# A change to a kernel

A Trainium2 kernel in Tile. Each change is traced through the code before it is run; then its result is given, and at the end why.

## The inputs

From the reference program:

~~~python
D_MODEL = 1024
BATCH = 1
SEQ = 256
DEPTH = 2
HEAD_DIM = 64
A_WIDTH = D_MODEL // 2
A_HEADS = A_WIDTH // HEAD_DIM
DILATED_BRANCHES = ((128, 1), (512, 4), (2048, 16))
BLOCK = 128
B_WIDTH = D_MODEL // 2
B_GROUPS = 4
B_GROUP_CH = B_WIDTH // B_GROUPS
CHUNK = 128
C_WIDTH = D_MODEL // 2
CONV_WIDTH = 31
D_WIDTH = D_MODEL // 2
D_HEADS = D_WIDTH // HEAD_DIM
N_BUCKETS = 32
MAX_DISTANCE = 2048
N_GROUPS = 4
EXPERTS_PER_GROUP = 4
N_EXPERTS = N_GROUPS * EXPERTS_PER_GROUP
EXPERT_TOP_K = 2
D_EXPERT = D_MODEL // 2
EPS = 1e-6
NEG = -1e30
N_EVEN = (DEPTH + 1) // 2
N_ODD = DEPTH // 2
DEPTH_2 = 1
GRID_W = 64
D_A = D_MODEL
A_BLOCKS = 16
A_BW = D_A // A_BLOCKS
CONV_W = 4
RG_C = 8.0
N_HEADS = 16
D_B = N_HEADS * HEAD_DIM
WIN_R = 8
WIN_C = 16
IN_SPLITS = (D_A, D_A, D_B, D_B, D_B, D_B, D_MODEL, D_MODEL)
IN_COLS = sum(IN_SPLITS)
_drawn_inputs = setup_inputs
def setup_inputs(seed=0):
    out = dict(first_inputs(seed))
    for name, value in second_inputs(seed + 1).items():
        if name != "x":
            out[name + "_2"] = value
    return out
def setup_inputs(seed=0):
    import zlib
    import numpy as np
    out = dict(_drawn_inputs(seed))
    spreads = {}
    factors = {'ev_gmlp_ln_g': 3.842,
     'ev_gmlp_ln_b': 8.0,
     'ev_b_s': 2.827,
     'od_b_dw': 7.937,
     'od_conv_ln_g': 2.678,
     'od_conv_ln_b': 8.0,
     'moe_b_group': 8.0,
     'moe_b_router': 8.0,
     'g_pre_2': 3.391,
     'b_r_f_2': 50.764,
     'b_i_f_2': 29.635,
     'b_r_b_2': 59.419,
     'b_i_b_2': 29.833,
     'rpb_2': 8.0,
     'g_final_2': 8.53,
     'conv_b_2': 4.234}
    for name, (base, spread) in spreads.items():
        noise = np.random.default_rng([zlib.crc32(name.encode()), seed]).standard_normal(out[name].shape)
        drawn = base * np.exp(spread * noise) if base else spread * noise
        out[name] = __import__('jax').numpy.asarray(drawn.astype(out[name].dtype))
    for name, factor in factors.items():
        out[name] = (out[name] * factor).astype(out[name].dtype)
    return out
~~~

## The kernel

This version passes the check below. Parts that the changes do not touch are left out, as marked.

~~~python
import math
from contextlib import ExitStack
import numpy as np
import concourse.bass as bass
import concourse.tile as tile
from concourse import mybir
from concourse._compat import with_exitstack
F32 = mybir.dt.float32
F32R = mybir.dt.float32r
BF = mybir.dt.bfloat16
I32 = mybir.dt.int32
AF = mybir.ActivationFunctionType
OP = mybir.AluOpType
AX = mybir.AxisListType
PSUM = bass.MemoryType.PSUM
P = 128
D = 1024
NT = 256
KD = D // P
EPS = 1e-6
NEG = -1e30
RING = 10
RING2 = 4
def _t5_bucket(dist):
    d = np.maximum(dist, 1).astype(np.float32)
    large = 16 + (np.log(d / 16) / np.log(2048 / 16) * 16).astype(np.int32)
    return np.where(dist < 16, dist, np.minimum(large, 31)).astype(np.int32)
def _ada(w):
    n = w.shape[1] // 256
    return w.reshape(KD, P, n, 256).transpose(2, 1, 0, 3)
def _ws(w):
    k, n = w.shape[0] // P, w.shape[1] // 256
    return w.reshape(k, P, n, 2, P).transpose(2, 1, 3, 0, 4)
def _ts(w):
    n = w.shape[1] // 512
    return w.reshape(2, 4, P, n, 512).transpose(3, 0, 2, 1, 4).reshape(2 * n, P, 4, 512)
def _col(v):
    return v.reshape(-1, P).T
COLS = {}
# ... lines 40 to 47 left out
NCOLS = _at
def _layout(i):
    A = {}
# ... lines 51 to 108 left out
def model(ctx: ExitStack, tc: tile.TileContext, A, out, stop=None):
    nc = tc.nc
    V, S, T, G = nc.vector, nc.scalar, nc.tensor, nc.gpsimd
    cst = ctx.enter_context(tc.tile_pool(name="cst", bufs=1))
    ringp = ctx.enter_context(tc.tile_pool(name="ring", bufs=RING2))
    ps = ctx.enter_context(tc.tile_pool(name="ps", bufs=2, space=PSUM))
    def bank(tag, name, shape=(P, 512), dt=F32):
        return ps.tile(list(shape), dt, name=name, tag=tag)
    plan, tiles = [], {}
    state = {"loaded": 0, "taken": 0, "freed": 0, "small": 0, "rings": ([], [])}
    def flat(ap):
        return ap.rearrange("p a b -> p (a b)") if len(ap.shape) == 3 else (
            ap.rearrange("p a b c -> p (a b c)") if len(ap.shape) == 4 else ap)
    def load():
        while state["loaded"] < len(plan):
            j = state["loaded"]
            small = j >= state["small"] or j % RING < RING2
            mine, n = state["rings"][small], RING2 if small else RING - RING2
            if len(mine) >= n and mine[-n] >= state["freed"]:
                break
            mine.append(j)
            w = (ringp if small else ringb).tile([P, 2048], F32, name="ring", tag="ring")
            nc.sync.dma_start(w, flat(plan[j]))
            tiles[j] = w
            state["loaded"] += 1
    def take():
        w = tiles.pop(state["taken"])
        state["taken"] += 1
        return w
    def free(n=1):
        state["freed"] += n
        load()
    def moe_plan(l):
        return [A[f"moe{l}"][e, t] for e in range(16) for t in range(6)]
    def some(n, a, b):
        return [A[n][t] for t in range(a, b)]
    plan += some("ada0", 0, 8) + some("ev_q", 0, 2) + some("ev_v", 0, 2) + some("ev_q", 2, 6) + some("ev_v", 2, 4)
    plan += some("ada0", 8, 24) + some("ev_o", 0, 4) + moe_plan(0)
    plan += some("ada1", 0, 8) + some("od_q", 0, 8) + some("od_v", 0, 2)
    plan += some("ada1", 8, 24) + some("od_o", 0, 4) + moe_plan(1)
    state["small"] = len(plan)
    plan += some("ada2", 0, 8) + some("b2_x", 0, 12) + some("b2_z", 0, 8) + some("b2_v", 0, 4)
    plan += some("b2_z", 8, 16) + some("ada2", 8, 12) + some("b2_z", 16, 24) + some("b2_o", 0, 4)
    cols = cst.tile([P, NCOLS], F32, name="cols")
    nc.sync.dma_start(cols, A["cols"])
    def col(n, k=None):
        a, w = COLS[n]
        return cols[:, a:a + w] if k is None else cols[:, a + k:a + k + 1]
    x = cst.tile([P, 2, D], F32, name="x")
    for t in range(2):
        nc.sync.dma_start(x[:, t], A["x"][t * P:(t + 1) * P])
    jp = cst.tile([P, P], F32, name="jp")
    G.iota(jp, pattern=[[1, P]], base=0, channel_multiplier=-1, allow_small_or_imprecise_dtypes=True)
    ident = cst.tile([P, P], F32, name="ident")
    V.tensor_scalar(ident, jp, 0.0, None, op0=OP.is_equal)
    eps = cst.tile([P, 1], F32, name="eps")
    V.memset(eps, EPS)
    ssq = cst.tile([P, 2, 2], F32, name="ssq")
    sel = cst.tile([P, P], F32, name="sel")
    V.memset(sel, 0.0)
    for j in range(4):
        V.memset(sel[32 * j:32 * j + 1, :], 1.0)
    identr = cst.tile([P, P], F32R, name="identr")
    V.tensor_copy(identr, ident)
    identb = cst.tile([P, P], BF, name="identb")
    V.tensor_copy(identb, ident)
    tri = cst.tile([P, P], BF, name="tri")
    V.tensor_scalar(tri, jp, 0.0, None, op0=OP.is_gt)
    onesb = cst.tile([P, P], BF, name="onesb")
    V.memset(onesb, 1.0)
    iota64 = cst.tile([P, 64], F32, name="iota64")
    G.iota(iota64, pattern=[[1, 64]], base=1, channel_multiplier=0, allow_small_or_imprecise_dtypes=True)
    slot = cst.tile([P, 1], F32, name="slot")
    for h in range(2):
        G.iota(slot[64 * h:64 * h + 64], pattern=[[0, 1]], base=1, channel_multiplier=1, allow_small_or_imprecise_dtypes=True)
    w4 = cst.tile([P, 4], F32, name="w4")
    G.iota(w4, pattern=[[-1, 4]], base=4, channel_multiplier=0, allow_small_or_imprecise_dtypes=True)
    par = cst.tile([P, 2, 4], F32, name="par")
    V.memset(par, 0.0)
    for i in range(2):
        V.memset(par[0:64, i, 2 * i:2 * i + 1], 1.0)
        V.memset(par[64:128, i, 2 * i + 1:2 * i + 2], 1.0)
    rbias = cst.tile([P, 2, 20], F32, name="rbias")
    sc_ = cst.tile([P, 16], F32, name="silu_c")
    S.activation(sc_, cols[:, 0:16], AF.Tanh, scale=0.5)
    V.scalar_tensor_tensor(sc_, sc_, 1.0, cols[:, 0:16], op0=OP.add, op1=OP.mult)
    V.tensor_scalar(sc_, sc_, 0.5, None, op0=OP.mult)
    def bcast(dst, src):
        n = dst.shape[0]
        G.dma_start(dst, bass.AP(tensor=src.tensor, offset=src.offset, ap=[[0, n], [1, src.shape[-1]]]))
    wk = ctx.enter_context(tc.tile_pool(name="wk", bufs=2))
    adap = ctx.enter_context(tc.tile_pool(name="ada", bufs=2))
    big = ExitStack()
    ctx.enter_context(big)
    ringb = big.enter_context(tc.tile_pool(name="ringb", bufs=RING - RING2))
    load()
    def ada_tile(ci, dst):
        w = take().rearrange("p (k n) -> p k n", k=KD)
        p = bank("A", "ada")
        for k in range(KD):
            j = k % 4
            T.matmul(p[32 * j:32 * j + 32, :256], sc_[:, 8 * ci + k:8 * ci + k + 1].to_broadcast([P, 32]),
                     w[:, k], start=k < 4, stop=k >= 4)
        S.activation(dst, p[:, :256], AF.Copy)
        free()
    def ada_cols(ci, n, dst):
        for t in range(n // 2):
            e = adap.tile([P, 512], F32, name="e", tag="e")
            ada_tile(ci, e[:, :256])
            for c in range(2):
                T.matmul(dst[:, 2 * t + c:2 * t + c + 1], e[:, c * P:c * P + P], sel[:, 0:1], start=True, stop=True)
    def ada_ab(ci, bsh, bsc, g, a, b):
        p = bank("B", "adac")
        ada_cols(ci, 8, p[:, 0:8])
        V.tensor_tensor(b, p[:, 0:8], col(bsh), op=OP.add)
        p = bank("B", "adac")
        ada_cols(ci, 8, p[:, 0:8])
        V.tensor_tensor(a, p[:, 0:8], col(bsc), op=OP.add)
        V.scalar_tensor_tensor(a, a, 1.0, col(g), op0=OP.add, op1=OP.mult)
    def ada_row(ci, row):
        for h in range(2):
            e = adap.tile([P, 512], F32, name="e", tag="e")
            ada_tile(ci, e[:, :256])
            ada_tile(ci, e[:, 256:])
            p = bank("B", "adar")
            T.matmul(p, sel, e, start=True, stop=True)
            V.tensor_tensor(row[:, h * 512:h * 512 + 512], p, row[:, h * 512:h * 512 + 512], op=OP.add)
    def ada_dup(ci, row):
        p = bank("B", "adar")
        for h in range(2):
            e = adap.tile([P, 512], F32, name="e", tag="e")
            ada_tile(ci, e[:, :256])
            ada_tile(ci, e[:, 256:])
            T.matmul(p[64 * h:64 * h + 64], sel[:, :64], e, start=True, stop=True)
        V.tensor_tensor(row, p, row, op=OP.add)
    mod = {}
    for n in ("a1_0", "b1_0", "a2_0", "b2_0", "a1_1", "b1_1", "a2_1", "b2_1", "a_2", "b_2"):
        mod[n] = cst.tile([P, 8], F32, name=n)
    g1row = cst.tile([P, D], F32, name="g1row")
    g2dup = cst.tile([P, 512], F32, name="g2dup")
    pools = {}
    def split(w):
        h = pools["hl"].tile([P, 1024], F32R, name="wh", tag="wh")
        l = pools["hl"].tile([P, 1024], F32R, name="wl", tag="wl")
        S.activation(h, w, AF.Copy)
        V.tensor_tensor(l, w, h.bitcast(F32), op=OP.subtract)
        return h, l
    def proj_ws(xh, xl, evac, yh=None, yl=None):
        w = take()
        for c in range(2):
            if c and yh is not None:
                xh, xl = yh, yl
            h, l = split(w[:, c * 1024:c * 1024 + 1024])
            p = bank("A", "pw")[:, :256]
            for k in range(KD):
                hk, lk = h[:, k * P:k * P + P], l[:, k * P:k * P + P]
                T.matmul(p, hk, xh[:, k], start=k == 0, stop=False)
                T.matmul(p, hk, xl[:, k], start=False, stop=False)
                T.matmul(p, lk, xh[:, k], start=False, stop=k == KD - 1)
            evac(c, p)
        free()
    def proj_ts(xh, xl, evac):
        p = [bank("A", "pt0"), bank("A", "pt1")]
        for kk in range(2):
            w = take()
            for q in range(2):
                h, l = split(w[:, q * 1024:q * 1024 + 1024])
                for c in range(2):
                    k = 4 * kk + 2 * q + c
                    hk, lk = h[:, c * 512:c * 512 + 512], l[:, c * 512:c * 512 + 512]
                    for t in range(2):
                        ts = slice(t * P, t * P + P)
                        T.matmul(p[t], xh[:, k, ts], hk, start=k == 0, stop=False)
                        T.matmul(p[t], xl[:, k, ts], hk, start=False, stop=False)
                        T.matmul(p[t], xh[:, k, ts], lk, start=False, stop=k == KD - 1)
            free()
        for t in range(2):
            evac(t, p[t])
    def rsqrt(dst, src, scale):
        n = list(src.shape)[1:]
        v = wk.tile([P] + n, F32, name="rv")
        i = wk.tile([P] + n, I32, name="ri")
        t = wk.tile([P] + n, F32, name="rt")
        V.tensor_scalar(v, src, scale, EPS, op0=OP.mult, op1=OP.add)
        V.tensor_scalar(i, v.bitcast(I32), 1, None, op0=OP.arith_shift_right)
        V.tensor_scalar(dst.bitcast(I32), i, -1.0, 1597463007.0, op0=OP.mult, op1=OP.add)
        for _ in range(3):
            V.tensor_tensor(t, dst, dst, op=OP.mult)
            V.scalar_tensor_tensor(t, t, -0.5, v, op0=OP.mult, op1=OP.mult)
            V.scalar_tensor_tensor(dst, t, 1.5, dst, op0=OP.add, op1=OP.mult)
    def square(t, hh):
        j = wk.tile([P, 512], F32, name="junk", tag="junk", bufs=1)
        S.activation(j, x[:, t, hh * 512:hh * 512 + 512], AF.Square, accum_out=ssq[:, t, hh:hh + 1])
    def norm_scale():
        ss = wk.tile([P, 2], F32, name="ss")
        rs = wk.tile([P, 2], F32, name="rs")
        V.tensor_tensor(ss, ssq[:, :, 0], ssq[:, :, 1], op=OP.add)
        rsqrt(rs, ss, 1.0 / D)
        return rs
    def norm(t_out):
        rs = norm_scale()
        for t in range(2):
            V.tensor_scalar(t_out[:, t], x[:, t], rs[:, t:t + 1], None, op0=OP.mult)
    def to_hT(tn, a, b, xh, xl):
        for k2 in range(4):
            p = bank("B", "tr")
            for c in range(2):
                for t in range(2):
                    k = 2 * k2 + c
                    T.transpose(p[:, c * 256 + t * P:c * 256 + t * P + P], tn[:, t, k * P:k * P + P], ident)
            for c in range(2):
                k = 2 * k2 + c
                f = wk.tile([P, NT], F32, name="hf")
                V.tensor_scalar(f, p[:, c * 256:c * 256 + 256], a[:, k:k + 1], b[:, k:k + 1], op0=OP.mult, op1=OP.add)
                S.activation(xh[:, k], f, AF.Copy)
                V.tensor_tensor(xl[:, k], f, xh[:, k].bitcast(F32), op=OP.subtract)
    def out_proj(oh, ol):
        for hh in range(2):
            def ev(t, p, hh=hh):
                tmp = wk.tile([P, 512], F32, name="t1")
                cs = slice(hh * 512, hh * 512 + 512)
                V.tensor_tensor(tmp, p, g1row[:, cs], op=OP.mult)
                V.tensor_tensor(x[:, t, cs], x[:, t, cs], tmp, op=OP.add)
                square(t, hh)
            proj_ts(oh, ol, ev)
    bcast(rbias.rearrange("p a b -> p (a b)"), A["rows"][0, 0:40])
    def moe_consts(l):
        a2, b2 = mod[f"a2_{l}"], mod[f"b2_{l}"]
        wr = cst.tile([P, KD, 20], F32, name="wr", tag="wr")
        lb = cst.tile([P, 20], F32, name="lb", tag="lb")
        G.dma_start(wr, A[f"rt{l}"])
        p = bank("A", "rbias")[:, :20]
        for k in range(KD):
            T.matmul(p, b2[:, k:k + 1].to_broadcast([P, P]), wr[:, k], start=k == 0, stop=k == KD - 1)
        V.tensor_tensor(lb, p, rbias[:, l], op=OP.add)
        V.tensor_tensor(wr, wr, a2[:, :, None].to_broadcast([P, KD, 20]), op=OP.mult)
        return wr, lb
    def moe(l, wr, lb):
        a2, b2 = mod[f"a2_{l}"], mod[f"b2_{l}"]
        with tc.tile_pool(name=f"moe{l}", bufs=1) as mp, tc.tile_pool(name=f"moew{l}", bufs=2) as mw:
            sm = lambda shape, n, dt=F32: mp.tile([P] + shape, dt, name=n)
            th = mp.tile([P, 2, D], F32R, name="th")
            tl = mp.tile([P, 2, D], F32R, name="tl")
            xT = mp.tile([P, KD, NT], F32, name="xT")
            for k2 in range(4):
                p = bank("B", "tr")
                for c in range(2):
                    for t in range(2):
                        k = 2 * k2 + c
                        T.transpose(p[:, c * 256 + t * P:c * 256 + t * P + P], x[:, t, k * P:k * P + P], ident)
                dst = xT[:, 2 * k2:2 * k2 + 2].rearrange("p a b -> p (a b)")
                if k2 % 2:
                    S.activation(dst, p, AF.Copy)
                else:
                    V.tensor_copy(dst, p)
            rs = norm_scale()
            lg = sm([2, 20], "lg")
            for t in range(2):
                pl = bank("A", "logits")[:, :20]
                for k in range(KD):
                    T.matmul(pl, xT[:, k, t * P:t * P + P], wr[:, k], start=k == 0, stop=k == KD - 1)
                V.scalar_tensor_tensor(lg[:, t], pl, rs[:, t:t + 1], lb, op0=OP.mult, op1=OP.add)
            w4b = w4[:, None, :].to_broadcast([P, 2, 4])
            def top(vals, n):
                m = sm([2], "m" + n)
                o = sm([2, 4], "o" + n)
                w = sm([2], "w" + n)
                V.tensor_reduce(m, vals, axis=AX.X, op=OP.max)
                V.tensor_tensor(o, vals, m[:, :, None].to_broadcast([P, 2, 4]), op=OP.is_equal)
                V.tensor_tensor(o, o, w4b, op=OP.mult)
                V.tensor_reduce(w, o, axis=AX.X, op=OP.max)
                V.tensor_tensor(o, o, w[:, :, None].to_broadcast([P, 2, 4]), op=OP.is_equal)
                return m, o
            gm, og = top(lg[:, :, 0:4], "g")
            le = sm([2, 4, 4], "le")
            for t in range(2):
                V.tensor_tensor(le[:, t], lg[:, t, 4:].rearrange("p (g e) -> p g e", g=4),
                                og[:, t, :, None].to_broadcast([P, 4, 4]), op=OP.mult)
            el = sm([2, 4], "el")
            V.tensor_reduce(el, le.rearrange("p t g e -> p t e g"), axis=AX.X, op=OP.add)
            m1, o1 = top(el, "1")
            e2 = sm([2, 4], "e2")
            V.scalar_tensor_tensor(e2, o1, -3e38, el, op0=OP.mult, op1=OP.add)
            mm2, o2 = top(e2, "2")
            se = sm([2, 4], "se")
            V.tensor_tensor(se, o1, o2, op=OP.add)
            Mb = sm([2, 16], "Mb", BF)
            for t in range(2):
                V.tensor_tensor(Mb[:, t].rearrange("p (g e) -> p g e", g=4), og[:, t, :, None].to_broadcast([P, 4, 4]),
                                se[:, t, None, :].to_broadcast([P, 4, 4]), op=OP.mult)
            pr = bank("A", "rank")[:, :48].rearrange("p (t n) -> p t n", t=3)
            T.matmul(pr[:, 0], tri, Mb[:, 0], start=True, stop=True)
            T.matmul(pr[:, 1], onesb, Mb[:, 0], start=True, stop=False)
            T.matmul(pr[:, 1], tri, Mb[:, 1], start=False, stop=True)
            T.matmul(pr[:, 2], onesb, Mb[:, 0], start=True, stop=False)
            T.matmul(pr[:, 2], onesb, Mb[:, 1], start=False, stop=True)
            r = sm([2, 16], "r")
            rb = sm([2, 16], "rb", BF)
            V.scalar_tensor_tensor(r, pr[:, 0:2], 1.0, Mb, op0=OP.add, op1=OP.mult)
            xb = sm([16], "xb")
# ... lines 409 to 423 left out
            V.tensor_tensor(ew[:, 1], mm2, m1, op=OP.subtract)
            S.activation(ew[:, 1], ew[:, 1], AF.Exp)
            V.tensor_scalar(ew[:, 0], ew[:, 1], 1.0, None, op0=OP.add)
            V.reciprocal(ew[:, 0], ew[:, 0])
            V.tensor_tensor(ew[:, 0], ew[:, 0], gw, op=OP.mult)
            V.tensor_tensor(ew[:, 1], ew[:, 1], ew[:, 0], op=OP.mult)
            ge = sm([2, 4], "ge")
            gates = sm([2, 16], "gates")
            for t in range(2):
                V.tensor_scalar(ge[:, t], o1[:, t], ew[:, 0, t:t + 1], None, op0=OP.mult)
                V.scalar_tensor_tensor(ge[:, t], o2[:, t], ew[:, 1, t:t + 1], ge[:, t], op0=OP.mult, op1=OP.add)
                V.tensor_tensor(gates[:, t].rearrange("p (g e) -> p g e", g=4), og[:, t, :, None].to_broadcast([P, 4, 4]),
                                ge[:, t, None, :].to_broadcast([P, 4, 4]), op=OP.mult)
            V.tensor_copy(rb, r)
            z = [[bank("C", "z"), bank("C", "z")], [bank("D", "z"), bank("D", "z")]]
            gc = sm([8], "gc")
            def gather(g, dst):
                oh = mw.tile([P, 2, 4, 64], F32R, name="oh")
                for t in range(2):
                    V.tensor_tensor(oh[:, t], iota64[:, None, :].to_broadcast([P, 4, 64]),
                                    r[:, t, 4 * g:4 * g + 4, None].to_broadcast([P, 4, 64]), op=OP.is_equal)
                for k2 in range(4):
                    p = bank("A", "gat")
                    for c in range(2):
                        k = 2 * k2 + c
                        ks = slice(k * P, k * P + P)
                        n = 0
                        for t in range(2):
                            for src in (th, tl):
                                T.matmul(p[:, c * 256:c * 256 + 256], src[:, t, ks], oh[:, t], start=n == 0, stop=n == 3)
                                n += 1
                    for c in range(2):
                        k = 2 * k2 + c
                        if c:
                            S.activation(dst[:, k], p[:, c * 256:c * 256 + 256], AF.Identity, scale=a2[:, k:k + 1], bias=b2[:, k:k + 1])
                        else:
                            V.tensor_scalar(dst[:, k], p[:, c * 256:c * 256 + 256], a2[:, k:k + 1], b2[:, k:k + 1], op0=OP.mult, op1=OP.add)
                pg = bank("B", "pg")[:, :8].rearrange("p (i e) -> p i e", i=2)
                for i in range(2):
                    for t in range(2):
                        T.matmul(pg[:, i], oh[:, t, 2 * i:2 * i + 2].bitcast(F32), gates[:, t, 4 * g:4 * g + 4], start=t == 0, stop=t == 1)
                gs = mw.tile([P, 2, 4], F32, name="gs")
                V.tensor_tensor(gs, pg, par, op=OP.mult)
                V.tensor_reduce(gc[:, 2 * g:2 * g + 2], gs, axis=AX.X, op=OP.add)
            def oht_of(e, off):
                p = bank("B", "oht")[:, :256]
                for t in range(2):
                    T.matmul(p[:, t * P:t * P + P], rb[:, t, e:e + 1].to_broadcast([P, P]), identb, start=True, stop=True)
                o = mw.tile([P, NT], F32R, name="oht")
                V.tensor_scalar(o, p, off, None, op0=OP.is_equal)
                return o
            def hidden(e, w, xg, gate, ht, done=None):
                u0 = 64 * (e % 2)
                us, gs_ = slice(u0, u0 + 64), slice(64 - u0, 128 - u0)
                for hh in range(2):
                    p = bank("A", "gu")[:, :256]
                    wg = w[2 * hh].rearrange("p (k n) -> p k n", k=KD)
                    wu = w[2 * hh + 1].rearrange("p (k n) -> p k n", k=KD)
                    for k in range(KD):
                        T.matmul(p[gs_], xg[:, k], wg[:, k], start=k == 0, stop=k == KD - 1)
                        T.matmul(p[us], xg[:, k], wu[:, k], start=k == 0, stop=k == KD - 1)
                    if done:
                        done(2)
                    hs = mw.tile([P, 256], F32, name="hs")
                    hd = mw.tile([P, 256], F32, name="hd")
                    S.activation(hs[us], p[gs_], AF.Silu)
                    V.scalar_tensor_tensor(hd[us], hs[us], gate, p[us], op0=OP.mult, op1=OP.mult)
                    pt = bank("B", "hidT")[:, :128].rearrange("p (c s) -> p c s", c=2)
                    for c in range(2):
                        T.transpose(pt[:, c], hd[us, c * P:c * P + P], ident[us, us])
                    V.tensor_copy(ht[:, 2 * hh:2 * hh + 2], pt)
            def down(w, ht):
                y = bank("B", "y")
                for kk in range(2):
                    wd = w[4 + kk].rearrange("p (c h n) -> p c h n", c=2, h=2)
                    for c in range(2):
                        k = 2 * kk + c
                        for h in range(2):
                            T.matmul(y[64 * h:64 * h + 64], ht[:, k], wd[:, c, h], start=k == 0, stop=k == 3)
                yf = mw.tile([P, 512], F32, name="yf")
                yh = mw.tile([P, 512], F32R, name="yh")
                yl = mw.tile([P, 512], F32R, name="yl")
                V.tensor_tensor(yf, y, g2dup, op=OP.mult)
                S.activation(yh, yf, AF.Copy)
                V.tensor_tensor(yl, yf, yh.bitcast(F32), op=OP.subtract)
                return yh, yl
            def scatter(o, yh, yl, first):
                for t in range(2):
                    for src in (yh, yl):
                        for h in range(2):
                            hs = slice(64 * h, 64 * h + 64)
                            T.matmul(z[t][h], o[hs, t * P:t * P + P], src[hs], start=first and src is yh,
                                     stop=src is yl, skip_group_check=True)
            def more_hidden(e, w, b, ht):
                us = slice(64 * (e % 2), 64 * (e % 2) + 64)
                oe = mp.tile([P, 2, 2, 64], F32R, name="oe")
                re = mp.tile([P, 2], F32, name="re")
                V.tensor_scalar(re, r[:, :, e], -64.0 * b, None, op0=OP.add)
                for t in range(2):
                    V.tensor_tensor(oe[:, t], iota64[:, None, :].to_broadcast([P, 2, 64]),
                                    re[:, t:t + 1, None].to_broadcast([P, 2, 64]), op=OP.is_equal)
                pe = bank("A", "gat")
                for k in range(KD):
                    ks = slice(k * P, k * P + P)
                    n = 0
                    for t in range(2):
                        for src in (th, tl):
                            T.matmul(pe[:, k * 64:k * 64 + 64], src[:, t, ks], oe[:, t, 0], start=n == 0, stop=n == 3)
                            n += 1
                xe = mp.tile([P, KD, 64], F32, name="xe")
                for k in range(KD):
                    V.tensor_scalar(xe[:, k], pe[:, k * 64:k * 64 + 64], a2[:, k:k + 1], b2[:, k:k + 1], op0=OP.mult, op1=OP.add)
                pq = bank("B", "pq")[:, :1]
                for t in range(2):
                    T.matmul(pq, oe[:, t].bitcast(F32), gates[:, t, e:e + 1], start=t == 0, stop=t == 1)
                ge1 = mp.tile([P, 1], F32, name="ge1")
                V.tensor_copy(ge1, pq)
                hidden(e, w, xe, ge1[us], ht)
            def more_down(e, w, b, ht):
                y = down(w, ht)
                off = mp.tile([P, 1], F32, name="off")
                V.tensor_scalar(off, slot, 64.0 * b, None, op0=OP.add)
                scatter(oht_of(e, off), *y, False)
            def more(nv, f):
                with tc.If(nv > 0):
                    f(1)
                    with tc.If(nv > 1):
                        f(2)
                        with tc.If(nv > 2):
                            f(3)
            hx = [mp.tile([P, 4, 64], F32, name=f"hx{b}") for b in range(3)]
            later = None
            for e in range(16):
                if e % 4 == 0:
                    xg = mw.tile([P, KD, 256], F32, name="xg")
                    gather(e // 4, xg)
                w = [take() for _ in range(6)]
                i = e % 4
                u0 = 64 * (e % 2)
                nv = nc.values_load(xi[0:1, e:e + 1], min_val=0, max_val=3)
                more(nv, lambda b: more_hidden(e, w, b, hx[b - 1]))
                ht = mw.tile([P, 4, 64], F32, name="ht")
                hidden(e, w, xg[:, :, 64 * i:64 * i + 64], gc[u0:u0 + 64, e // 2:e // 2 + 1], ht, done=free)
                y = down(w, ht)
                scatter(oht_of(e, slot), *y, e == 0)
                more(nv, lambda b: more_down(e, w, b, hx[b - 1]))
                free(2)
            for h in range(2):
                for t in range(2):
                    cs = slice(h * 512, h * 512 + 512)
                    V.tensor_tensor(x[:, t, cs], z[t][h], x[:, t, cs], op=OP.add)
                    square(t, h)
    with tc.tile_pool(name="hl0", bufs=3) as pools["hl"], tc.tile_pool(name="act0", bufs=1) as pools["act"], \
            tc.tile_pool(name="a0", bufs=1) as a0:
        bcast(g1row, A["drows"][0])
        relb = a0.tile([P, 8, 256], F32, name="relb")
        G.dma_start(relb, A["relb"])
        wst = a0.tile([P, 4, P], F32, name="wst")
        G.dma_start(wst, A["wst"])
        rows = a0.tile([P, 1536], F32, name="rows")
        bcast(rows, A["rows"][0, 40:])
        dl = wk.tile([P, 256], F32, name="dl", tag="sb")
        G.iota(dl, pattern=[[-1, 256]], base=128, channel_multiplier=1, allow_small_or_imprecise_dtypes=True)
        cnt = wk.tile([P, 256], F32, name="cntb", tag="pb")
        V.tensor_scalar(cnt, dl, 128.0, None, op0=OP.is_le)
        for st in (4, 16):
            mi = wk.tile([P, 256], I32, name="mi", tag="t1")
            V.tensor_copy(mi, dl)
            V.tensor_scalar(mi, mi, st - 1, None, op0=OP.bitwise_and)
            mf = wk.tile([P, 256], F32, name="mf", tag="hf")
            V.tensor_copy(mf, mi)
            V.scalar_tensor_tensor(cnt, mf, 0.0, cnt, op0=OP.is_equal, op1=OP.add)
        ge = wk.tile([P, 256], F32, name="ge", tag="hf")
        V.tensor_scalar(ge, dl, 0.0, None, op0=OP.is_ge)
        V.tensor_tensor(cnt, cnt, ge, op=OP.mult)
        V.tensor_scalar(ge, cnt, 0.0, NEG, op0=OP.is_equal, op1=OP.mult)
        lc = wk.tile([P, 256], F32, name="lc", tag="sg")
        V.tensor_scalar(lc, cnt, 2.0, math.log(2.0), op0=OP.is_equal, op1=OP.mult)
        V.tensor_tensor(ge, ge, lc, op=OP.add)
        V.tensor_scalar(lc, cnt, 3.0, math.log(3.0), op0=OP.is_equal, op1=OP.mult)
        V.tensor_tensor(cnt, ge, lc, op=OP.add)
        V.tensor_tensor(relb, relb, cnt[:, None, :].to_broadcast([P, 8, 256]), op=OP.add)
        wsm = a0.tile([P, 4, P], F32, name="wsm")
        G.affine_select(wsm, wst, pattern=[[0, 4], [1, P]], compare_op=OP.is_ge, fill=0.0, base=0, channel_multiplier=-1)
        for t in range(2):
            for h in range(2):
                square(t, h)
        ada_ab(0, "bsh1_0", "bsc1_0", "n1_0", mod["a1_0"], mod["b1_0"])
        tn = a0.tile([P, 2, D], F32, name="tn")
        norm(tn)
        xh = pools["act"].tile([P, KD, NT], F32R, name="xh", tag="xh")
        xl = pools["act"].tile([P, KD, NT], F32R, name="xl", tag="xl")
        to_hT(tn, mod["a1_0"], mod["b1_0"], xh, xl)
        qT = a0.tile([P, 4, NT], F32, name="qT")
        kT = a0.tile([P, 4, NT], F32, name="kT")
        uT = a0.tile([P, 4, NT], F32, name="uT")
        vg = a0.tile([P, 2, 2, 512], F32, name="vg", tag="tn")
# ... lines 621 to 625 left out
            def ev(c, p, i=i):
                j = 2 * i + c
                if j < 4:
                    V.tensor_scalar(qT[:, j], p, 0.125, None, op0=OP.mult)
                else:
                    V.tensor_copy(kT[:, j - 4], p)
            proj_ws(xh, xl, ev)
        proj_ts(xh, xl, lambda t, p: V.tensor_copy(v[:, t], p))
        oh = pools["act"].tile([P, KD, NT], F32R, name="xh", tag="xh")
        ol = pools["act"].tile([P, KD, NT], F32R, name="xl", tag="xl")
        st6 = a0.tile([P, 2, 6], F32, name="st6")
        mv = a0.tile([P, 2, 2], F32, name="mv")
        lrs = a0.tile([P, 2], F32, name="lrs")
# ... lines 639 to 642 left out
        for t in range(2):
# ... lines 644 to 649 left out
            t1 = wk.tile([P, 4, P], F32, name="t1")
# ... lines 651 to 654 left out
        for hp in range(4):
            po = bank("D", "po")[:, :256]
            for s in range(2):
# ... lines 658 to 661 left out
                sb = wk.tile([P, 384], F32, name="sb")
                mx = wk.tile([P, 4], F32, name="mx")
# ... lines 664 to 666 left out
                dn = wk.tile([P, 2], F32, name="dn")
# ... lines 668 to 670 left out
                dg = wk.tile([P, 2, P], F32, name="dg")
# ... lines 672 to 677 left out
                pb = wk.tile([P, 384], F32, name="pb")
                S.activation(pb, pt[:, :384], AF.Copy)
                T.matmul(po[r], v[:, 0, h * 64:h * 64 + 64], pb[:, 0:256], start=True, stop=False)
                T.matmul(po[r, 128:256], v[:, 1, h * 64:h * 64 + 64], pb[:, 256:384], start=False, stop=True)
            S.activation(oh[:, hp], po, AF.Copy)
            V.tensor_tensor(ol[:, hp], po, oh[:, hp].bitcast(F32), op=OP.subtract)
# ... lines 684 to 699 left out
    with tc.tile_pool(name="hl1", bufs=3) as pools["hl"], tc.tile_pool(name="act1", bufs=1) as pools["act"], \
            tc.tile_pool(name="a1", bufs=1) as a1:
        bcast(g1row, A["drows"][1])
        negtri = a1.tile([P, P], F32, name="negtri")
        V.tensor_scalar(negtri, jp, 0.0, -1.0, op0=OP.is_le, op1=OP.mult)
        negone = a1.tile([P, P], F32, name="negone")
        V.memset(negone, -1.0)
        meanw = a1.tile([P, P], F32, name="meanw")
        V.memset(meanw, 1.0 / 512)
        msk = a1.tile([P, 2, P], F32R, name="msk")
        for c in range(2):
            V.tensor_scalar(msk[:, c], jp, 0.0, NEG, op0=OP.is_le, op1=OP.mult)
        wdw = a1.tile([P, 124], F32, name="wdw")
        V.tensor_scalar(wdw, col("wdw"), 0.5, None, op0=OP.mult)
        ada_ab(0, "bsh1_1", "bsc1_1", "n1_1", mod["a1_1"], mod["b1_1"])
        tn = a1.tile([P, 2, D], F32, name="tn")
        norm(tn)
        xh = pools["act"].tile([P, KD, NT], F32R, name="xh", tag="xh")
        xl = pools["act"].tile([P, KD, NT], F32R, name="xl", tag="xl")
        to_hT(tn, mod["a1_1"], mod["b1_1"], xh, xl)
        glu = a1.tile([P, 4, 30 + NT], F32, name="glu")
        V.memset(glu[:, :, 0:30], 0.0)
        cv = a1.tile([P, 4, NT], F32, name="cv")
        qT = a1.tile([P, 4, NT], F32, name="qT")
        kT = a1.tile([P, 4, NT], F32, name="kT")
        for i in range(8):
            hold = {}
            def ev(c, p, i=i, hold=hold):
                if i < 4:
                    if c == 0:
                        hold["s"] = wk.tile([P, NT], F32, name="sg")
# ... lines 731 to 740 left out
        v = a1.tile([P, 2, 512], F32, name="v")
        proj_ts(xh, xl, lambda t, p: V.tensor_copy(v[:, t], p))
        def conv(c):
            V.tensor_scalar(cv[:, c], glu[:, c, 0:NT], wdw[:, c * 31:c * 31 + 1], col("bdw", c), op0=OP.mult, op1=OP.add)
            for j in range(1, 31):
                V.scalar_tensor_tensor(cv[:, c], glu[:, c, j:j + NT], wdw[:, c * 31 + j:c * 31 + j + 1], cv[:, c], op0=OP.mult, op1=OP.add)
        oh = pools["act"].tile([P, KD, NT], F32R, name="xh", tag="xh")
        ol = pools["act"].tile([P, KD, NT], F32R, name="xl", tag="xl")
        tc.keep_in_program_order(S.preload_act_table_set("natural_log_exp_and_others"))
        for hp in range(4):
            po = bank("D", "po")[:, :256]
            for s in range(2):
                h, r = 2 * hp + s, slice(64 * s, 64 * s + 64)
                zz = bank("C", "zz")
                T.matmul(zz[:, 0:128], kT[r, hp, 128:256], qT[r, hp, 128:256], start=True, stop=False, skip_group_check=True)
                T.matmul(zz[:, 128:384], kT[r, hp, 0:128], qT[r, hp, 0:256], start=False, stop=False, skip_group_check=True)
                T.matmul(zz[:, 0:256], identr, msk, start=False, stop=True, skip_group_check=True)
                ab = wk.tile([P, 384], F32, name="sb")
                S.activation(ab, zz[:, :384], AF.Abs)
                S.activation(ab, ab, AF.Exp, scale=-1.0)
                S.activation(ab, ab, AF.Ln, bias=1.0)
                V.scalar_tensor_tensor(ab, zz[:, :384], 0.0, ab, op0=OP.max, op1=OP.add)
                T.matmul(zz[:, 0:128], negtri, ab[:, 0:128], start=False, stop=False, skip_group_check=True)
                T.matmul(zz[:, 128:384], negtri, ab[:, 128:384], start=False, stop=False, skip_group_check=True)
                T.matmul(zz[:, 256:384], negone, ab[:, 0:128], start=False, stop=True, skip_group_check=True)
                at = wk.tile([P, 384], F32, name="pb")
                S.activation(at, zz[:, :384], AF.Exp)
                T.matmul(po[r], v[:, 0, h * 64:h * 64 + 64], at[:, 128:384], start=True, stop=False)
                T.matmul(po[r, 128:256], v[:, 1, h * 64:h * 64 + 64], at[:, 0:128], start=False, stop=True)
            S.activation(oh[:, 4 + hp], po, AF.Copy)
            V.tensor_tensor(ol[:, 4 + hp], po, oh[:, 4 + hp].bitcast(F32), op=OP.subtract)
# ... lines 772 to 775 left out
        sq = a1.tile([P, 4, NT], F32, name="sq")
# ... lines 777 to 782 left out
        rs = wk.tile([P, NT], F32, name="sg")
# ... lines 784 to 810 left out
    with tc.tile_pool(name="hl2", bufs=2) as pools["hl"], tc.tile_pool(name="act2", bufs=2) as pools["act"], \
            tc.tile_pool(name="b2", bufs=1) as b2, tc.tile_pool(name="b2w", bufs=2) as bw:
        grow = g1row
        fg = b2.tile([P, D], F32, name="fg", tag="qT")
        bcast(fg, A["drows"][3])
        tn = b2.tile([P, 2, D], F32, name="tn", tag="kT")
# ... lines 817 to 824 left out
        xh = pools["act"].tile([P, KD, NT], F32R, name="xh", tag="xh")
        xl = pools["act"].tile([P, KD, NT], F32R, name="xl", tag="xl")
        to_hT(tn, mod["a_2"], mod["b_2"], xh, xl)
        bcast(grow, A["drows"][2])
        lam = b2.tile([P, 16], F32, name="lam")
        sn = b2.tile([P, 16], F32, name="sn")
        sp_ = b2.tile([P, 16], F32, name="sp_")
        le = b2.tile([P, 16], F32, name="le")
# ... lines 833 to 836 left out
        V.tensor_scalar(sn, le, 2.0, None, op0=OP.add)
        V.reciprocal(sn, sn)
        V.tensor_tensor(le, le, sn, op=OP.mult)
        V.tensor_tensor(sn, le, le, op=OP.mult)
# ... lines 841 to 844 left out
        V.tensor_tensor(sp_, sp_, le, op=OP.mult)
        V.scalar_tensor_tensor(sp_, lam, 0.0, sp_, op0=OP.max, op1=OP.add)
        V.tensor_scalar(sn, sp_, -8.0, None, op0=OP.mult)
        V.tensor_scalar(sp_, sp_, 8.0, None, op0=OP.mult)
        xc = b2.tile([P, KD, NT], F32, name="xc", tag="xc")
        ys = b2.tile([P, KD, NT], F32, name="ys")
        zb = b2.tile([P, KD, NT], F32, name="zb")
        qT = b2.tile([P, KD, NT], F32, name="qT")
        kT = b2.tile([P, KD, NT], F32, name="kT")
        def lru(q):
            R = b2.tile([P, 4, 2, NT], F32, name="lr", tag="lr")
            I = b2.tile([P, 4, 2, NT], F32, name="li", tag="li")
            a = b2.tile([P, 4, 2, NT], F32, name="la", tag="la")
            cs = slice(4 * q, 4 * q + 4)
            for j in range(4):
                c = 4 * q + j
                lw = bw.tile([P, 4, 64], F32, name="lw")
# ... lines 862 to 870 left out
            for j in range(4):
# ... lines 872 to 875 left out
                w = bw.tile([P, 2, NT], F32, name="w")
# ... lines 877 to 886 left out
        for i in range(12):
            def ev(c, p, i=i):
                j = 2 * i + c
                if j < 8:
                    xp = bw.tile([P, NT + 3], F32, name="xp")
# ... lines 892 to 904 left out
        def tanh1(p):
            f = wk.tile([P, NT], F32, name="sg")
            S.activation(f, p, AF.Tanh, scale=0.5)
            return f
        for i in range(4):
            proj_ws(xh, xl, lambda c, p, i=i: V.scalar_tensor_tensor(zb[:, 2 * i + c], tanh1(p), 1.0, p, op0=OP.add, op1=OP.mult))
        yh = pools["act"].tile([P, KD, NT], F32R, name="xh", tag="xh")
        yl = pools["act"].tile([P, KD, NT], F32R, name="xl", tag="xl")
        for i in range(4):
            def ev(c, p, i=i):
                j = 2 * i + c
                f = wk.tile([P, NT], F32, name="hf")
                V.scalar_tensor_tensor(f, tanh1(p), 1.0, p, op0=OP.add, op1=OP.mult)
                V.scalar_tensor_tensor(f, f, 0.5, ys[:, j], op0=OP.mult, op1=OP.mult)
                S.activation(yh[:, j], f, AF.Copy)
                V.tensor_tensor(yl[:, j], f, yh[:, j].bitcast(F32), op=OP.subtract)
            proj_ws(xh, xl, ev)
        v = b2.tile([P, 2, D], F32, name="v", tag="la")
        for hh in range(2):
            proj_ts(xh, xl, lambda t, p, hh=hh: V.tensor_copy(v[:, t, hh * 512:hh * 512 + 512], p))
        mg = b2.tile([P, KD, NT], F32, name="mg", tag="xc")
        for i in range(8):
            hold = {}
            def ev(c, p, i=i, hold=hold):
                if c == 0:
                    hold["s"] = tanh1(p)
                else:
                    V.scalar_tensor_tensor(mg[:, i], hold["s"], 1.0, p, op0=OP.add, op1=OP.mult)
            proj_ws(xh, xl, ev, yh, yl)
        yh = pools["act"].tile([P, KD, NT], F32R, name="xh", tag="xh")
        yl = pools["act"].tile([P, KD, NT], F32R, name="xl", tag="xl")
        for hp in range(8):
            nb = bw.tile([P, 2, 384], F32, name="nb")
            G.dma_start(nb, A["nb"][:, 2 * hp:2 * hp + 2])
            po = bank("D", "po")[:, :256]
            for s in range(2):
                h, r = 2 * hp + s, slice(64 * s, 64 * s + 64)
                sc = bank("C", "sc").rearrange("p (t n) -> p t n", t=2)
                sb = wk.tile([P, 2, 256], F32, name="sb", tag="sb")
                mx = wk.tile([P, 4], F32, name="mx")
                dn = wk.tile([P, 2], F32, name="dn")
# ... lines 946 to 953 left out
                dg = wk.tile([P, 2, P], F32, name="dg")
# ... lines 955 to 960 left out
                pb = wk.tile([P, 2, 256], F32, name="pb", tag="pb")
# ... lines 962 to 964 left out
            f = wk.tile([P, NT], F32, name="hf")
            V.scalar_tensor_tensor(f, po, 0.5, zb[:, hp], op0=OP.mult, op1=OP.mult)
            S.activation(yh[:, hp], f, AF.Copy)
            V.tensor_tensor(yl[:, hp], f, yh[:, hp].bitcast(F32), op=OP.subtract)
        ada_row(1, grow)
        V.tensor_scalar(grow, grow, 0.5, None, op0=OP.mult)
        for i in range(8):
            hold = {}
            def ev(c, p, i=i, hold=hold):
                if c == 0:
                    hold["s"] = tanh1(p)
                else:
                    f = wk.tile([P, NT], F32, name="hf")
                    V.scalar_tensor_tensor(f, hold["s"], 1.0, p, op0=OP.add, op1=OP.mult)
                    V.tensor_tensor(mg[:, i], mg[:, i], f, op=OP.add)
            proj_ws(xh, xl, ev, yh, yl)
        oh = pools["act"].tile([P, KD, NT], F32R, name="xh", tag="xh")
        ol = pools["act"].tile([P, KD, NT], F32R, name="xl", tag="xl")
# ... lines 983 to 986 left out
        fg = b2.tile([P, D], F32, name="fg2", tag="qT")
        bcast(fg, A["drows"][4])
        tn = b2.tile([P, 2, D], F32, name="tnf", tag="kT")
# ... lines 990 to 993 left out
def _build(ins):
    import concourse.bacc as bacc
    nc = bacc.Bacc("TRN2", target_bir_lowering=False, num_devices=1)
    A = {n: nc.dram_tensor(n, a.shape, mybir.dt.from_np(a.dtype), kind="ExternalInput").ap() for n, a in ins.items()}
    out = nc.dram_tensor("out", (NT, D), F32, kind="ExternalOutput").ap()
    with tile.TileContext(nc) as tc:
        model(tc, A, out)
    return nc
def kernel(**inputs):
    from concourse.bass_utils import run_bass_kernel_spmd
    ins = _layout(inputs)
    nc = _build(ins)
    r = run_bass_kernel_spmd(nc, [ins], core_ids=[0])
    return r.results[0]["out"].reshape(1, NT, D)
~~~

## The check

Each version is built for the chip and then run in the instruction-level simulator with its race detector on. The run must end, and the outputs must be finite and agree with the reference within bounds. A version can fail by a data race, a semaphore race, a deadlock, NaN or inf, wrong values, a read of memory that it has not written, or a refusal by the build. The simulator fills memory that was never written with NaN and refuses most reads of bytes that still belong to an earlier tile. Tile gives a tile its slot at its first write; tiles of one tag take their slots in the order in which the code first writes them, while other ready work may be reordered; a deadlock over slots is found when the kernel is built. The race detector takes semaphore waits and drains, with what follows from them, as order. Queue order serves between TensorE's matmuls and transposes, except in the row-tile case below; on another engine it does not order a compute instruction's write after an earlier compute instruction's read, whatever the distance. It also counts as data races, when nothing orders them, two engines on one PSUM bank and 32-partition quadrant, reads included; two matmuls from different row tiles of one tiling mode into one bank and quadrant; and two Pool instructions in which different Q7 cores both read or both write the same 16 partitions, the cores being counted from each operand's start partition. A wait on an engine's compute instruction covers its earlier compute instructions. Most reads of SBUF or PSUM bytes last written under another tensor's name are refused, padding included.

## Change 1, to the kernel above

~~~diff
--- before.py
+++ after.py
@@ -176,6 +176,8 @@
     V.tensor_scalar(tri, jp, 0.0, None, op0=OP.is_gt)
     onesb = cst.tile([P, P], BF, name="onesb")
     V.memset(onesb, 1.0)
+    zerob = cst.tile([P, 512], BF, name="zerob")
+    V.memset(zerob, 0.0)
     iota64 = cst.tile([P, 64], F32, name="iota64")
     G.iota(iota64, pattern=[[1, 64]], base=1, channel_multiplier=0, allow_small_or_imprecise_dtypes=True)
     slot = cst.tile([P, 1], F32, name="slot")
@@ -349,7 +351,7 @@
             sm = lambda shape, n, dt=F32: mp.tile([P] + shape, dt, name=n)
             th = mp.tile([P, 2, D], F32R, name="th")
             tl = mp.tile([P, 2, D], F32R, name="tl")
-            xT = mp.tile([P, KD, NT], F32, name="xT")
+            xT = mw.tile([P, KD, NT], F32, name="xT", tag="xg")
             for k2 in range(4):
                 p = bank("B", "tr")
                 for c in range(2):
@@ -465,11 +467,11 @@
                 gs = mw.tile([P, 2, 4], F32, name="gs")
                 V.tensor_tensor(gs, pg, par, op=OP.mult)
                 V.tensor_reduce(gc[:, 2 * g:2 * g + 2], gs, axis=AX.X, op=OP.add)
-            def oht_of(e, off):
+            def oht_of(e, off, tag=""):
                 p = bank("B", "oht")[:, :256]
                 for t in range(2):
                     T.matmul(p[:, t * P:t * P + P], rb[:, t, e:e + 1].to_broadcast([P, P]), identb, start=True, stop=True)
-                o = mw.tile([P, NT], F32R, name="oht")
+                o = mw.tile([P, NT], F32R, name="oht", tag="oht" + tag)
                 V.tensor_scalar(o, p, off, None, op0=OP.is_equal)
                 return o
             def hidden(e, w, xg, gate, ht, done=None):
@@ -492,7 +494,7 @@
                     for c in range(2):
                         T.transpose(pt[:, c], hd[us, c * P:c * P + P], ident[us, us])
                     V.tensor_copy(ht[:, 2 * hh:2 * hh + 2], pt)
-            def down(w, ht):
+            def down(w, ht, tag=""):
                 y = bank("B", "y")
                 for kk in range(2):
                     wd = w[4 + kk].rearrange("p (c h n) -> p c h n", c=2, h=2)
@@ -500,19 +502,22 @@
                         k = 2 * kk + c
                         for h in range(2):
                             T.matmul(y[64 * h:64 * h + 64], ht[:, k], wd[:, c, h], start=k == 0, stop=k == 3)
-                yf = mw.tile([P, 512], F32, name="yf")
-                yh = mw.tile([P, 512], F32R, name="yh")
-                yl = mw.tile([P, 512], F32R, name="yl")
+                yf = mw.tile([P, 512], F32, name="yf", tag="yf" + tag)
+                yh = mw.tile([P, 512], F32R, name="yh", tag="yh" + tag)
+                yl = mw.tile([P, 512], F32R, name="yl", tag="yl" + tag)
                 V.tensor_tensor(yf, y, g2dup, op=OP.mult)
                 S.activation(yh, yf, AF.Copy)
                 V.tensor_tensor(yl, yf, yh.bitcast(F32), op=OP.subtract)
                 return yh, yl
-            def scatter(o, yh, yl, first):
+            for zz in z:
+                for p in zz:
+                    T.matmul(p, zerob[:, :P], zerob, start=True, stop=True, skip_group_check=True)
+            def scatter(o, yh, yl):
                 for t in range(2):
                     for src in (yh, yl):
                         for h in range(2):
                             hs = slice(64 * h, 64 * h + 64)
-                            T.matmul(z[t][h], o[hs, t * P:t * P + P], src[hs], start=first and src is yh,
+                            T.matmul(z[t][h], o[hs, t * P:t * P + P], src[hs], start=False,
                                      stop=src is yl, skip_group_check=True)
             def more_hidden(e, w, b, ht):
                 us = slice(64 * (e % 2), 64 * (e % 2) + 64)
@@ -540,10 +545,10 @@
                 V.tensor_copy(ge1, pq)
                 hidden(e, w, xe, ge1[us], ht)
             def more_down(e, w, b, ht):
-                y = down(w, ht)
+                y = down(w, ht, "x")
                 off = mp.tile([P, 1], F32, name="off")
                 V.tensor_scalar(off, slot, 64.0 * b, None, op0=OP.add)
-                scatter(oht_of(e, off), *y, False)
+                scatter(oht_of(e, off, "x"), *y)
             def more(nv, f):
                 with tc.If(nv > 0):
                     f(1)
@@ -564,10 +569,12 @@
                 more(nv, lambda b: more_hidden(e, w, b, hx[b - 1]))
                 ht = mw.tile([P, 4, 64], F32, name="ht")
                 hidden(e, w, xg[:, :, 64 * i:64 * i + 64], gc[u0:u0 + 64, e // 2:e // 2 + 1], ht, done=free)
-                y = down(w, ht)
-                scatter(oht_of(e, slot), *y, e == 0)
+                if e:
+                    scatter(*later)
+                later = (oht_of(e, slot), *down(w, ht))
                 more(nv, lambda b: more_down(e, w, b, hx[b - 1]))
                 free(2)
+            scatter(*later)
             for h in range(2):
                 for t in range(2):
                     cs = slice(h * 512, h * 512 + 512)
~~~

### Trace

1. The diff in order.
 - `zerob`, a [128, 512] BF tile in `cst`, is memset to 0 (1 KiB per partition).
 - `xT` moves from `mp` to `mw` under tag `xg`.
 - `oht_of` and `down` take a suffix, so `oht`, `yf`, `yh`, `yl` gain twin tags ending in `x`.
 - Four matmuls of zeros write the `z` banks (tags C and D). `scatter` loses `first` and always uses `start=False`.
 - `more_down` uses suffix `"x"`.
 - In the expert loop, the scatter of expert e moves to trip e+1 through `later`, with a last one after the loop.

2. `zerob`: `V.memset(zerob, 0.0)` writes all 512 columns, and only the new matmuls read it. In `T.matmul(p, zerob[:, :P], zerob, start=True, stop=True, ...)` the stationary operand is [128, 128] and the moving operand [128, 512], both bf16 in SBUF. The output is [128, 512] fp32, exactly one 2 KiB bank. Operands and size are legal.

3. `xT` in `mw`: its size is 8·256·4 = 8192 bytes, the same as `xg`. With two buffers the first writes run: xT slot 0, group 0 slot 1, group 1 slot 0, group 2 slot 1, group 3 slot 0. Does group 1 land on a live `xT`? The last readers of `xT` are the logits matmuls, long before `gather(1)`, so Tile's release wait can be met. All eight k slices of `xT` are written by the four `k2` trips before the logits read them.

4. Space. Inside a moe, 8 KiB leaves `mp`. `mw` gains 2·1 KiB for `ohtx` and 3·2·2 KiB for the others, 14 KiB. With `zerob` the net is +7 KiB.
 The printed moe tiles are now: `mw` 4096 + 64 + 2048 + 2048 + 2048 + 12288 + 16384 + 2048 + 14336 = 55360 bytes; `mp` 8192 + 8192 + 3072 + 1024 + 2048 plus about 1.3 KiB of small tiles. Together that is about 79 KiB.
 Phase 0's own pools print 24576 (`hl0`) + 16384 (`act0`) + 8192 + 2048 + 2048 + 6144 + 8192 + 12288 = 79872 bytes before `v`, 4 KiB if it has its own slot. Two such sets could not stand together beside the 80 KiB of rings, so the moe appears to run outside phase 0's pools, and its new peak is of phase 0's order. Phase 0 itself grows only by `zerob`'s 1 KiB. The absolute total cannot be formed: `NCOLS` and several tiles are in left-out lines. The printed lines show no overflow.

5. Do the zero matmuls leave the right written bits? As the Trainium skill's PSUM page states, a first matmul clears the bits over the bank and the written quadrants, overwrites, and sets the bits of its columns. Each of the four covers all 128 partitions and 512 columns, so every element holds 0 with its bit set. Every later `start=False` scatter adds.
 The old flag was needed because the first writer overwrote. Now the first writer may be `more_down(0, ...)`, which runs in trip 0 while the plain scatter of expert 0 waits until trip 1. Both orders accumulate onto 0, and a skipped `If` leaves the zeros intact.

6. Row tiles. `scatter` uses `o[hs, ...]` and `src[hs]`: h=0 is rows 0–63 into `z[t][0]`, h=1 is rows 64–127 into `z[t][1]`. The two row tiles never share a bank. The zero matmul has K=128, another tiling mode, in the same bank as a K=64 scatter. Is it ordered ahead of that scatter?
 The plain scatter waits on `o`, which VectorE makes from the `oht` matmul. With the zero matmuls issued where they stand, they precede that matmul in the TensorE queue, and a wait on it covers them. The same chain guards `more_down(0)`. If they were issued later, their write-after-write dependency would still put them before the scatter, and the pair is not two row tiles of one tiling mode. The suspicion does not hold.

7. Banks C and D: `z` takes two of each, as before, now at the zero matmuls. Earlier C and D users such as `po` are evacuated by ScalarE or VectorE, and Tile's release wait precedes the zero write. The next access by another engine is the final `V.tensor_tensor(x[:, t, cs], z[t][h], ...)`, after all scatters by dependency. No bank is shared between engines without a wait.

8. Loop by hand.
 - e=0: `if e` is false; `later = (oht_of(0, slot), *down(w, ht))` gives (o, yh, yl); `more_down(0)` follows.
 - e=1: `hidden`, then `scatter(*later)` for expert 0, then new `oht`, `yf`, `yh`, `yl` in the second slots.
 - e=2: scatter of 1, then the first slots are rewritten; expert 0's readers finished in trip 1.
 - e=7: scatter of 6, then tiles of 7.
 - e=15: scatter of 14, tiles of 15, `more_down(15)`; after the loop, scatter of 15.
 Sixteen plain scatters occur, one per expert. The tuple order matches `scatter(o, yh, yl)`, and no caller still passes a `first` argument.

9. Deadlock over slots: `later` stays live across `more_down(e)` and the next trip's `more_hidden`. Inside the nested `If`s, b=1, 2, 3 take `x` slots 0, 1, 0; the reader for slot 0's reuse is the b=1 scatter, already traced. These tags never touch the slots of `later`, so no branch waits for a reader placed after it. `oe` and `xe` are likewise tiles written only inside branches.
 PSUM tag B now sees `oht` before `y` in the plain path. VectorE evacuates each before the deferred scatter, so neither bank is held by `later`.

10. Ring weights: `free` runs twice with 2 inside `hidden` and once with 2 at the end, six per expert. `down` and `more_down` read `w[4]` and `w[5]` before the last `free(2)`. The deferred scatter reads only `o`, `yh`, `yl`, so reloads wait on no later instruction.

11. Names: the new loop rebinds `zz` and `p` in `moe`, but the helpers that use `p` assign their own. `z` is unchanged. In `scatter`, `hs` and `src` are local. `o` is fully written for both t before it is read, and `yh`, `yl` span 512 columns.

12. Values: the same terms are summed in another order in fp32, with an exact 0 as seed. The change is at rounding level.

13. The riskiest new access is the first `start=False` scatter onto `z`, possibly from `more_down(0)`. It is closed by `T.matmul(p, zerob[:, :P], zerob, start=True, ...)` over each full bank. Next comes `later` living across the branches, closed by the `"x"` tags. The remaining doubt is the SBUF total, which cannot be formed. The forecast is a pass.

Verdict before the run: it passes the check (chance of passing: 88 in 100).

### Result

The version passed the check.

## Why change 1 passed

A near version deadlocked:

~~~text
DeadlockException: Deadlock detected!
Tile oh_7990 (needed by I-7991, InstTensorTensor from kernel.py::445) is waiting for a slot of tag 'oh' (without tag= or offset=, a tile's tag is its name) of pool 'moew0' (bufs=2); all of that tag's slots are held by oh_3822, oh_5906.
Tile yh_2214 (needed by I-2203, BassTileConditionalBlock from kernel.py::553) is waiting for a slot of tag 'yh' (without tag= or offset=, a tile's tag is its name) of pool 'moew0' (bufs=2); only 1 of that tag's slots is held (by yh_2198), but this control-flow block can't start until as many are free as its body uses.
[cut]
~~~

From that version to this one (the hunks that bear on the fault; one other is left out):

~~~diff
--- before.py
+++ after.py
@@ -468,9 +468,9 @@
                 V.tensor_tensor(gs, pg, par, op=OP.mult)
                 V.tensor_reduce(gc[:, 2 * g:2 * g + 2], gs, axis=AX.X, op=OP.add)
-            def oht_of(e, off):
+            def oht_of(e, off, tag=""):
                 p = bank("B", "oht")[:, :256]
                 for t in range(2):
                     T.matmul(p[:, t * P:t * P + P], rb[:, t, e:e + 1].to_broadcast([P, P]), identb, start=True, stop=True)
-                o = mw.tile([P, NT], F32R, name="oht")
+                o = mw.tile([P, NT], F32R, name="oht", tag="oht" + tag)
                 V.tensor_scalar(o, p, off, None, op0=OP.is_equal)
                 return o
@@ -495,5 +495,5 @@
                         T.transpose(pt[:, c], hd[us, c * P:c * P + P], ident[us, us])
                     V.tensor_copy(ht[:, 2 * hh:2 * hh + 2], pt)
-            def down(w, ht):
+            def down(w, ht, tag=""):
                 y = bank("B", "y")
                 for kk in range(2):
@@ -503,7 +503,7 @@
                         for h in range(2):
                             T.matmul(y[64 * h:64 * h + 64], ht[:, k], wd[:, c, h], start=k == 0, stop=k == 3)
-                yf = mw.tile([P, 512], F32, name="yf")
-                yh = mw.tile([P, 512], F32R, name="yh")
-                yl = mw.tile([P, 512], F32R, name="yl")
+                yf = mw.tile([P, 512], F32, name="yf", tag="yf" + tag)
+                yh = mw.tile([P, 512], F32R, name="yh", tag="yh" + tag)
+                yl = mw.tile([P, 512], F32R, name="yl", tag="yl" + tag)
                 V.tensor_tensor(yf, y, g2dup, op=OP.mult)
                 S.activation(yh, yf, AF.Copy)
@@ -546,8 +546,8 @@
                 hidden(e, w, xe, ge1[us], ht)
             def more_down(e, w, b, ht):
-                y = down(w, ht)
+                y = down(w, ht, "x")
                 off = mp.tile([P, 1], F32, name="off")
                 V.tensor_scalar(off, slot, 64.0 * b, None, op0=OP.add)
-                scatter(oht_of(e, off), *y)
+                scatter(oht_of(e, off, "x"), *y)
             def more(nv, f):
                 with tc.If(nv > 0):
~~~

The place most likely to break is the slots of tag `yh` (with `yl` and `oht`) in the `mw` pool, two per tag. The deferral keeps `later = (oht_of(e, slot), *down(w, ht))` alive past `more(nv, lambda b: more_down(e, w, b, hx[b - 1]))` until the next trip's `scatter(*later)`.

In the near version the branch's `down(w, ht)` drew on the same tags. The message gives the rule: a control-flow block "can't start until as many are free as its body uses". One `yh` slot was held by yh_2198, whose last reader, the deferred scatter, is written after the block. The nested body writes `yh` up to three times, so the block needs more than the one free slot and can never start. The message's `oh` line is likely a consequence of this stall.

Here `y = down(w, ht, "x")` and `oht_of(e, off, "x")` give the branch its own tags, `yhx` and the rest. No tile outside the branch holds them, so the block finds both slots free, and the held tile waits only for a plain scatter. The build and the simulator run passed.

Values hold because `T.matmul(p, zerob[:, :P], zerob, start=True, ...)` covers each full `z` bank: zeros with the bits set, onto which every scatter adds, per the PSUM skill page.

On a chip. No chip run of this version is shown, and a pass in the simulator leaves that open.

The trace in hindsight. Step 9 decided it: "These tags never touch the slots of `later`". The block rule it did not state, that a body needs its slots free before it starts, comes from the message.

One figure is false: step 4's "about 79 KiB" for the printed moe tiles. Its own terms, 55360 + 22528 bytes plus about 1.3 KiB, make about 77 KiB; 79 is the count in thousands of bytes. Nothing in the forecast turns on it. Step 4 also rested on left-out lines for its total, and its guess that the moe runs outside phase 0's pools stays unprinted; the pass settles that the space fits. Its `mw` sum recounts to 55360. Step 6's doubt over ordering of zero matmul and scatter is settled for the simulator only.

To carry over. To carry over, the rule is this: when a tile's last read is moved past an `If` block, check that the block's body takes no slot of that tile's tag, or that as many of that tag's slots stay free as its body uses, since the block starts only when its slots are free.
